# A change to a kernel

A Trainium2 kernel in raw Bass. Each change is traced through the code before it is run; then its result is given, and at the end why.

## The inputs

From the reference program:

~~~python
D_MODEL = 1024
BATCH = 1
SEQ = 256
DEPTH = 2
N_A_LAYERS = DEPTH // 2
N_B_LAYERS = DEPTH - N_A_LAYERS
N_DENSE = (DEPTH + 1) // 2
N_MOE = DEPTH // 2
HEAD_DIM = 64
N_HEADS = D_MODEL // HEAD_DIM
LORA_DECAY = 64
LORA_ICLR = 64
LORA_VRES = 32
LORA_GATE = 160
GN_EPS = 64e-5
LN_EPS = 1e-5
MOBA_BLOCK = 256
MOBA_TOPK = 3
QUERY_CHUNK = 64
D_FF = 2816
N_EXPERTS = 8
TOP_K_EXPERTS = 2
D_FF_EXPERT = 3584
DEEPNORM_ALPHA = (2.0 * DEPTH) ** 0.25
DEEPNORM_BETA = (8.0 * DEPTH) ** -0.25
GRID_W = 64
CTX_LEN = 256
EPS = 1e-6
NEG_INF = -1e30
NA_HEADS = 8
NA_HEAD_DIM = 64
NA_WIN_ROWS = 8
NA_WIN_COLS = 16
NA_WIDTH = NA_HEADS * NA_HEAD_DIM
ML_HEADS = 4
ML_HEAD_DIM = 128
ML_WIDTH = ML_HEADS * ML_HEAD_DIM
ML_CHUNK = 128
ML_CONV = 3
ML_GATES = 4 * ML_HEADS
EVEN_IN = 3 * NA_WIDTH + 4 * ML_WIDTH + ML_GATES
EVEN_OUT = NA_WIDTH + ML_WIDTH
MLA_HEADS = 16
MLA_NOPE = 64
MLA_ROPE = 32
MLA_V = 64
MLA_QK_DIM = MLA_NOPE + MLA_ROPE
MLA_Q_RANK = 256
MLA_KV_RANK = 128
def setup_inputs(seed=0):
    out = dict(first_inputs(seed))
    for name, value in second_inputs(seed + 1).items():
        if name != "x":
            out[name + "_2"] = value
    return out
def setup_inputs(seed=0):
    import zlib
    import numpy as np
    out = dict(_drawn_inputs(seed))
    spreads = {}
    factors = {'rwkv_decay_w1': 8.0,
     'rwkv_decay_w2': 8.0,
     'rwkv_iclr_a0': 5.005,
     'rwkv_iclr_a1': 4.636,
     'rwkv_iclr_a2': 4.84,
     'rwkv_k_k': 4.723,
     'rwkv_k_a': 4.995,
     'rwkv_gn_g': 4.918,
     'rwkv_gn_b': 8.0,
     'ffn_conv_b_2': 4.297,
     'ev_conv_b_2': 8.0,
     'ev_rpb_2': 8.0,
     'od_q_norm_g_2': 8.0,
     'od_kv_norm_g_2': 3.126}
    for name, (base, spread) in spreads.items():
        noise = np.random.default_rng([zlib.crc32(name.encode()), seed]).standard_normal(out[name].shape)
        drawn = base * np.exp(spread * noise) if base else spread * noise
        out[name] = jnp.asarray(drawn.astype(out[name].dtype))
    for name, factor in factors.items():
        out[name] = (out[name] * factor).astype(out[name].dtype)
    return out
~~~

## The kernel

This version passes the check below. Parts that the changes do not touch are left out, as marked.

~~~python
import math
from contextlib import ExitStack
import concourse.bass as bass
from concourse import mybir
F32 = mybir.dt.float32
U32 = mybir.dt.uint32
F32R = mybir.dt.float32r
ALU = mybir.AluOpType
ACT = mybir.ActivationFunctionType
AX = mybir.AxisListType.X
P = 128
D = 1024
KT = D // P
T = 256
TT = T // P
CH = 2048
# ... lines 17 to 24 left out
        self.h, self.n, self.base = handle, 0, 0
    def up(self, by=1):
        self.n += by
        return self.h, by
    def at(self, k):
        return self.h, self.base + k
    def now(self):
        return self.h, self.n
class Kern:
    def __init__(self, nc, ctx, ins, out):
        self.nc, self.ctx, self.i, self.out = nc, ctx, ins, out
# ... lines 36 to 38 left out
        self.landed = [sem(f"weights_landed{s}") for s in range(R)]
# ... lines 40 to 42 left out
        self.load = Sig(sem("small_loads"))
# ... lines 44 to 52 left out
        self.wkv = {n: Sig(sem(f"wkv_{n}")) for n in (
            "w_made", "w_kept", "d_made", "d_kept", "side_made", "side_kept", "eyes", "zeros", "norm_ask",
            "norm_root", "norm_loaded")}
# ... lines 56 to 60 left out
        self.gating = {n: Sig(sem(f"gating_{n}")) for n in (
            "gated", "asked", "given", "summed", "u_made", "u_turned", "peaked", "peaks_back", "args_made", "tapped",
            "active", "rows_kept")}
        self.scan = {n: Sig(sem(f"scan_{n}")) for n in (
            "spread", "broad", "weights", "scored", "keyed", "added", "grown", "weighted", "summed", "scaled", "mixed",
            "read", "turned", "norm_ask", "norm_root", "normed", "flipped", "placed", "gain_in")}
        self.ps = [ctx.enter_context(nc.psum_tensor(f"bank{b}", [P, 512], F32)) for b in range(8)]
        self.plan, self.taken, self.issued, self.later = [], 0, 0, []
        self.ident = sb("ident", [P, P])
        self.ones = sb("ones", [P, P])
        self.junk = sb("junk", [P, 1])
        self.wide = sb("condition_wide", [P, KT, 32])
        self.nphase, self.uniq = 0, 0
    def sig(self, n):
        out = self.free_sigs[:n]
        for s in out:
            s.base = s.n
        return out
    def begin(self):
        self.nphase += 1
        for s in (self.used, self.dve, self.act, self.pool, self.load):
            s.base = s.n
        self.used.base = self.taken
        return self.nc.Block(f"phase{self.nphase}", no_gpsimd_drain=True)
# ... lines 85 to 89 left out
    def stream(self, sp):
        for dst, src in self.later:
            load(self, sp, dst, src)
        self.later = []
        while self.issued < min(self.taken + R, len(self.plan)):
            n = self.issued
            if n >= R:
                sp.wait_ge(self.used.h, n - R + 1)
            sp.dma_start(self.ring[:, n % R, :], self.plan[n]).then_inc(self.landed[n % R], 16)
            self.issued += 1
    def v(self, eng, ins, sig=None):
        s = sig or self.dve
        ins.then_inc(*s.up())
        eng.wait_ge(*s.now())
    def a(self, eng, ins, sig=None):
        s = sig or self.act
        ins.then_inc(*s.up())
        eng.wait_ge(*s.now())
    def g(self, eng, ins, sig=None):
# ... lines 109 to 111 left out
def scratch(K, st, *shapes):
    K.uniq += 1
    return [st.enter_context(K.nc.sbuf_tensor(f"s{K.uniq}_{n}", list(s), F32)) for n, s in enumerate(shapes)]
def load(K, eng, dst, src):
    eng.dma_start(dst, src).then_inc(*K.load.up(16))
def bc(ap, shape):
    return ap.broadcast_to(list(shape))
# ... lines 119 to 122 left out
        def _(pool):
            K.g(pool, nc.gpsimd.memset(K.ident[:, :], 0.0))
            K.g(pool, nc.gpsimd.memset(K.ones[:, :], 1.0))
            K.g(pool, nc.gpsimd.memset(K.wide[:, :, :], 0.0))
            K.g(pool, nc.gpsimd.affine_select(out=K.ident[:, :], in_=K.ident[:, :], compare_op=ALU.not_equal,
                                              fill=1.0, base=0, pattern=[[-1, P]], channel_multiplier=1))
        @block.sync
        def _(sp):
            K.stream(sp)
def load_phase(K, pairs):
    with K.begin() as block:
        @block.scalar
        def _(act):
            for dst, src in pairs:
                load(K, act, dst, src)
            act.wait_ge(*K.load.now())
class Split:
    def __init__(self, K, st, chunks, depth, rows=None):
        self.K, self.first, self.rows = K, K.taken, rows
# ... lines 142 to 144 left out
        self.hi, self.lo = new("w_high", 2 * depth, CH // 2), new("w_low", 2 * depth, CH // 2)
# ... lines 146 to 148 left out
        self.half, self.high, self.low = K.free_sigs[11:14]
# ... lines 150 to 153 left out
    def at(self, c, i):
        return c % self.depth * 2 + i
    def act(self, act, done):
        K = self.K
# ... lines 158 to 171 left out
        K = self.K
# ... lines 173 to 184 left out
def linear_cols(K, jobs, zero=None):
    nc = K.nc
    evac, zeroed = K.sig(2)
# ... lines 188 to 207 left out
            def _(pool):
                K.g(pool, nc.gpsimd.memset(zero, 0.0), zeroed)
        @block.scalar
        def _(act):
            n = 0
            if zero is not None:
                act.wait_ge(*zeroed.at(1))
            for x, chunks, fn in jobs:
                tok = x.shape[2]
                nb = tok // 256
                for c in range(chunks):
                    act.wait_ge(*K.used.at(n + 1))
                    for h in range(2):
                        o = K.ps[n % 3 * 2 + (h if nb == 2 else 0)][:, (0 if nb == 2 else h * tok):][:, 0:tok]
                        last = fn(act, c, h, o)
                    K.a(act, last, evac)
                    n += 1
        @block.sync
        def _(sp):
            K.stream(sp)
def mm_rows(K, pe, x, kts, first=True, final=True, banks=(0, 1, 2, 3), tts=TT):
# ... lines 229 to 239 left out
def linear_rows(K, x, kts, evac, tts=TT, after=None, sqrts=None, root_bufs=(), depth=2, loads=(), tail=None):
# ... lines 241 to 268 left out
            def _(act):
                for dst, src in loads:
                    load(K, act, dst, src)
                if depth:
                    parts.act(act, chunks)
                if sqrts:
                    roots(K, act, *sqrts, root_bufs)
                if tail:
                    tail[1](act)
            @block.vector
            def _(dve):
                if depth:
                    parts.dve(dve, chunks)
                if loads:
                    dve.wait_ge(*K.load.now())
                dve.wait_ge(*K.used.at(chunks))
                if tail:
                    tail[2](dve)
                for tt in range(0 if tail else tts):
                    for h in range(2):
                        K.v(dve, evac(dve, tt, h, K.ps[tt * 2 + h][:, :]))
                if after:
                    after(dve)
            @block.sync
            def _(sp):
                K.stream(sp)
def to_cols(K, rows, cols, tiles, tts=TT, evac=None, width=P, zero=None):
    nc = K.nc
    done, read = K.sig(2)
    jobs = [(tt, j) for tt in range(tts) for j in range(tiles)]
    with K.begin() as block:
        @block.tensor
        def _(pe):
            for n, (tt, j) in enumerate(jobs):
                if n % 4 == 0 and n >= 32:
                    pe.wait_ge(*read.at(n // 4 - 7))
                last = nc.tensor.transpose(K.ps[n // 4 % 8][0:width, n % 4 * P:n % 4 * P + P],
                                           rows(tt, j), K.ident[:, :])
                if n % 4 == 3 or n == len(jobs) - 1:
                    last.then_inc(*done.up())
        @block.scalar
        def _(act):
            for n, (tt, j) in enumerate(jobs):
                if n % 4 == 0:
                    act.wait_ge(*done.at(n // 4 + 1))
                src = K.ps[n // 4 % 8][0:width, n % 4 * P:n % 4 * P + P]
                last = evac(j, tt, src) if evac else nc.scalar.activation(cols(j, tt), src, ACT.Copy)
                if n % 4 == 3 or n == len(jobs) - 1:
                    last.then_inc(*read.up())
            act.wait_ge(*read.now())
        if zero is not None:
            @block.gpsimd
            def _(pool):
                K.g(pool, nc.gpsimd.memset(zero, 0.0))
        @block.sync
        def _(sp):
            K.stream(sp)
def roots(K, act, ask, given, bufs):
    for n, buf in enumerate(bufs):
        act.wait_ge(*ask.at(n + 1))
        K.nc.scalar.activation(buf, buf, ACT.Sqrt).then_inc(*given.up())
def rsqrt(K, dve, ins, buf, sqrts):
    ask, given = sqrts
    K.v(dve, ins, ask)
    dve.wait_ge(*given.at(ask.n - ask.base))
    K.v(dve, K.nc.vector.reciprocal(buf, buf))
def layer_norm(K, dve, z, out, small, g, b, width, groups, eps, sqrts):
    nc = K.nc
    st, mv, rs = small
# ... lines 338 to 350 left out
def gated_hidden(K, st, x, hid, chunks, conv=None):
# ... lines 352 to 448 left out
        def _(sp):
            K.stream(sp)
def rwkv_front(K, units, cols, bones, hsel, bonus, dstate, edge, loads):
    nc, i = K.nc, K.i
    V, A = nc.vector, nc.scalar
    S = K.front
    unit = lambda n, pat="p (j t) -> p j t", **kw: units[:, n, :].rearrange(pat, **kw)
    w0, a0, k_k, k_a, r_k = (cols[:, n, :] for n in range(5))
    xx, vr, gr = unit(0, j=KT), unit(0, j=TT), unit(1, j=TT)
    rT, kT, aT, dec = (unit(n, j=KT) for n in (2, 3, 4, 5))
# ... lines 459 to 461 left out
    AR = units[:, 12:14, :].rearrange("p u (j c a t) -> p (u j) c a t", j=KT // 2, c=TT, a=2)
# ... lines 463 to 467 left out
    def up(ins, name):
        return ins.then_inc(S[name].h, 1)
    def at(name, n):
        return S[name].h, n
# ... lines 472 to 671 left out
            def _(sp):
                fetch(sp, "x_loaded", (xT[:, :, :], i["x_cols"]))
                fetch(sp, "low_loaded", (w1s[:, :, :], i["decay_w1"]), (a1s[:, :, :], i["iclr_a1"]),
                      (g1s[:, :, :], i["gate_g1"]))
                fetch(sp, "low2_loaded", (w2s[:, :], i["decay_w2"]), (a2s[:, :], i["iclr_a2"]),
                      (g2a[:, :], i["gate_g2"][0:P, :]), (g2b[:, :], i["gate_g2"][P:160, :]))
                K.stream(sp)
# ... lines 679 to 682 left out
        S = lambda *s: scratch(K, st, *s)
        units, = S([P, 14, CH])
        unit = lambda n, pat="p (j t) -> p j t", **kw: units[:, n, :].rearrange(pat, **kw)
        cols, = S([P, 5, KT])
# ... lines 687 to 701 left out
        project_residual_norm(K, st, yT, KT, xr, h1, 0, depth=1, loads=[(xr, i["x_rows"])])
def project_residual_norm(K, st, hT, kts, x, out, n, depth=2, loads=()):
# ... lines 704 to 711 left out
        for tt in range(TT):
            z = out[:, tt, :].unsqueeze(1)
            layer_norm(K, dve, z, z, (st_, mv, rs), g[:, :], b[:, :], D, 1, 1e-5, sqrts)
    linear_rows(K, hT, range(kts), evac, after=after, sqrts=sqrts, root_bufs=[rs[:, :]] * TT,
                depth=depth, loads=loads)
def wkv(K, AR, Bt, Kt, vr, G0, G1, G2, G3, Dm, DTs, Wm, tri, level, Brow, Krow, Sbd, dstate, bones, yr, gr, bonus, gg, gb, small):
    nc = K.nc
    V = nc.vector
    S = K.wkv
    XV, SV = AR[:, :, 0, 0, :], AR[:, :, 0, 1, :]
    G = (G0, G1, G2, G3)
    def up(ins, name):
        return ins.then_inc(S[name].h, 1)
# ... lines 725 to 895 left out
        def _(pool):
            for buf in (G2, G1, G3):
                up(nc.gpsimd.memset(buf[:, :, :], 0.0), "zeros")
            pool.wait_ge(S["zeros"].h, 3)
# ... lines 900 to 1032 left out
        def _(sp):
            K.stream(sp)
def attention(K, st, units, outs, room=None):
    nc = K.nc
    V = nc.vector
    N, NG = len(units), len(outs)
    width = lambda u: units[u][1].shape[1]
# ... lines 1040 to 1042 left out
    scored, ready, expd, turned, copied, applied, divided, flipped, landed = K.sig(9)
# ... lines 1044 to 1132 left out
        def _(sp):
            K.stream(sp)
# ... lines 1135 to 1141 left out
def causal_attention(K, h2, h3):
    i = K.i
    with ExitStack() as st:
        hT, kT, oT = scratch(K, st, *[[P, KT, T]] * 3)
        qT, = scratch(K, st, [P, 16, T])
        vr, mask = scratch(K, st, [P, TT, D], [P, P])
        K.uniq += 1
        one, low = (st.enter_context(K.nc.sbuf_tensor(f"s{K.uniq}_{n}", [P, P], F32R)) for n in ("one", "causal"))
# ... lines 1150 to 1159 left out
        units, outs = [], []
        for half in range(2):
# ... lines 1162 to 1188 left out
    V = nc.vector
# ... lines 1190 to 1192 left out
        rt, lg, cmp_, eq, rank, gates, e8, m8, nm, low = scratch(
            K, st, [P, KT, NE], [P, TT, NE], [P, TT, NE, NE], [P, TT, NE, NE], [P, TT, NE], [P, TT, NE],
            [P, TT, NE], [P, TT, NE], [P, TT], [P, NE, NE])
# ... lines 1196 to 1251 left out
            def _(act):
                K.a(act, nc.scalar.activation(K.wide[:, :, 0:2], cT[:, :, :], ACT.Silu))
                act.wait_ge(*req.at(1))
                K.a(act, nc.scalar.activation(e8[:, :, :], e8[:, :, :], ACT.Exp), got)
            @block.sync
            def _(sp):
                K.stream(sp)
# ... lines 1259 to 1262 left out
            def _(pe):
                n = pe.value_load(flag[0:1, 0:1], min_val=0, max_val=T)
                with pe.If(n > CAP):
                    dense[0](pe)
                with pe.Else():
                    routed[0](pe)
            @block.scalar
            def _(act):
                n = act.value_load(flag[0:1, 0:1], min_val=0, max_val=T)
                with act.If(n > CAP):
                    dense[1](act)
                with act.Else():
                    routed[1](act)
            @block.vector
            def _(dve):
                n = dve.value_load(flag[0:1, 0:1], min_val=0, max_val=T)
                with dve.If(n > CAP):
                    dense[2](dve)
                with dve.Else():
                    routed[2](dve)
# ... lines 1283 to 1302 left out
    V = nc.vector
    sg, hrow, hidT = scratch(K, st, [P, TT, 512], [P, TT, 512], [P, 4, T])
    gated, hready, added, tready, turned = K.dense_gated, K.dense_hid, K.dense_added, K.dense_flipped, K.dense_turned
# ... lines 1306 to 1379 left out
def routed_experts(K, h3, acc, gates, slot, iota, st):
    nc = K.nc
    V = nc.vector
# ... lines 1383 to 1389 left out
    S = K.routed
# ... lines 1391 to 1394 left out
    gate, up, flip = K.ps[0][0:CAP, :], K.ps[1][0:CAP, :], K.ps[4][:, 0:4 * CAP]
# ... lines 1396 to 1473 left out
        for half in range(2):
# ... lines 1475 to 1530 left out
    def vector(dve):
# ... lines 1532 to 1558 left out
        def turned(n):
# ... lines 1560 to 1593 left out
        for half in range(2):
# ... lines 1595 to 1598 left out
T2 = 2 * T
EPS = 1e-6
def adaln(K, x4, coef, grow, hT, loads):
    nc, i = K.nc, K.i
    V = nc.vector
    S = K.begun
    for s in S.values():
        s.base = s.n
    tokens, gains, norm_ask, norm_root, normed, squared, summed, rooted, ready, turned, placed = (S[n] for n in (
        "tokens", "gains", "norm_ask", "norm_root", "normed", "squared", "summed", "rooted", "ready", "turned", "placed"))
    with ExitStack() as st:
# ... lines 1610 to 1612 left out
        junk, root, diag = scratch(K, st, [P, D], [P, 4], [P, 4, P])
        hotted, gread, copied, done = K.sig(4)
        with K.begin() as block:
# ... lines 1616 to 1644 left out
            def _(pe):
                def spread(n):
                    l, p = divmod(n, 6)
                    pe.wait_ge(*copied.at(2 * n + 2))
# ... lines 1649 to 1664 left out
                def turn(tt):
                    pe.wait_ge(*ready.at(tt + 1))
                    for q in range(2):
# ... lines 1668 to 1673 left out
                        last.then_inc(*turned.up())
                for b in range(26):
                    if b < 24:
                        if b >= 2:
                            pe.wait_ge(*copied.at(b - 1))
# ... lines 1679 to 1696 left out
            def _(dve):
# ... lines 1698 to 1707 left out
                dve.wait_ge(*squared.at(4))
                K.v(dve, V.tensor_scalar(root[:, :], root[:, :], 1.0 / D, EPS, ALU.mult, ALU.add), summed)
                dve.wait_ge(*rooted.at(1))
# ... lines 1711 to 1714 left out
                for tt in range(4):
                    for q in range(2):
                        dve.wait_ge(*turned.at(2 * tt + q + 1))
# ... lines 1718 to 1720 left out
                dve.wait_ge(*K.load.now())
                row = 0
                for l in range(2):
                    for n in range(2):
                        dve.wait_ge(*done.at(6 * l + 3 * n + 3))
                        for who in range(2 - l):
# ... lines 1727 to 1732 left out
                            K.v(dve, V.tensor_tensor(grow[:, row, :], grow[:, row, :], gng[:, 2 * l + n, :], ALU.mult))
                            row += 1
                    m = K.ps[5 * l][:, 0:64].rearrange("p (q j w) -> p q j w", q=4, w=2)
                    for n in range(2):
                        for who in range(2):
                            K.v(dve, V.tensor_tensor(coef[:, l, n, who, 1, :], m[:, 2 * n, :, who], ab[:, l, 2 * n, :],
                                                     ALU.add))
                            s = coef[:, l, n, who, 0, :]
                            K.v(dve, V.tensor_tensor(s, m[:, 2 * n + 1, :, who], ab[:, l, 2 * n + 1, :], ALU.add))
                            K.v(dve, V.scalar_tensor_tensor(s, s, 1.0, ng[:, l, 2 * n, :], ALU.add, ALU.mult))
                    if l == 0:
                        dve.wait_ge(*placed.at(8))
                        for who in range(2):
                            for j in range(KT):
                                h = hT[:, j, who * T:(who + 1) * T]
                                last = V.tensor_scalar(h, h, coef[:, 0, 0, who, 0, j:j + 1], coef[:, 0, 0, who, 1, j:j + 1],
                                                       ALU.mult, ALU.add)
                        K.v(dve, last)
            @block.sync
            def _(sp):
                sp.dma_start(g[:, :], i["ln_g"][3].partition_broadcast(P)).then_inc(*gains.up(16))
                sp.dma_start(b_[:, :], i["ln_b"][3].partition_broadcast(P)).then_inc(*gains.up(16))
                sp.dma_start(x4[:, TT:2 * TT, :], i["ctx_rows"]).then_inc(*tokens.up(16))
                for dst, src in [(ab[:, :, :, :], i["ada_b_cols"]), (ng[:, :, :, :], i["norm_g_cols"])] + loads:
                    load(K, sp, dst, src)
                for n in range(4):
# ... lines 1759 to 1785 stand in the diff
    S = K.passing
    for s in S.values():
        s.base = s.n
    squared, summed, rooted, renewed, summed2, squared2, rooted2, ready, turned, placed = (S[n] for n in (
        "squared", "summed", "rooted", "renewed", "summed2", "squared2", "rooted2", "ready", "turned", "placed"))
    halves, root, root2, diag = scratch(K, st, [P, 4, 2], [P, 4], [P, 4], [P, 2, P])
    junk, scaled = room
    hT, coef = nxt or (None, None)
    def tensor(pe):
        if not nxt:
            return
        for tt in range(tts):
            pe.wait_ge(*ready.at(tt + 1))
            for b in range(2):
                for m in range(4):
                    j = 4 * b + m
                    last = nc.tensor.matmul(K.ps[2 * tt + b][:, m * P:(m + 1) * P], x[:, tt, j * P:(j + 1) * P],
                                            diag[:, tt % 2, :], start=True, stop=True)
                last.then_inc(*turned.up())
    def scalar(act):
        def square(tt):
            for h in range(2):
                n = 2 * tt + h
                if n >= 2:
                    act.wait_ge(*squared.at(n - 1))
                elif tt == 0 and h == 0:
                    act.wait_ge(*K.used.now())
                nc.scalar.activation(junk[:, h, :], K.ps[n][:, :], ACT.Square, accum_out=halves[:, tt, h:h + 1])\
                    .then_inc(*squared.up())
        def square2(tt):
            act.wait_ge(*renewed.at(tt + 1))
            act.wait_ge(*squared.at(min(2 * tt + 6, 2 * tts)))
            if tt:
                act.wait_ge(*squared2.at(tt))
            nc.scalar.activation(junk[:, 0:2, :].rearrange("p h n -> p (h n)"), x[:, tt, :], ACT.Square,
                                 accum_out=root2[:, tt:tt + 1]).then_inc(*squared2.up())
        def place(tt):
            act.wait_ge(*turned.at(2 * tt + 1))
# ... lines 1824 to 1827 left out
        for tt in range(min(2, tts)):
            square(tt)
        for s in range(tts + (2 if nxt else 0)):
            if s < tts:
                act.wait_ge(*summed.at(s + 1))
                nc.scalar.activation(root[:, s:s + 1], root[:, s:s + 1], ACT.Sqrt).then_inc(*rooted.up())
# ... lines 1834 to 1837 left out
            if nxt:
                if 0 <= s - 1 < tts:
                    act.wait_ge(*summed2.at(s))
                    nc.scalar.activation(root2[:, s - 1:s], root2[:, s - 1:s], ACT.Sqrt).then_inc(*rooted2.up())
# ... lines 1842 to 1845 left out
        if nxt:
            act.wait_ge(*placed.at(tts))
    def vector(dve):
        def total(tt):
            dve.wait_ge(*squared.at(2 * tt + 2))
# ... lines 1851 to 1854 left out
        for s in range(tts + (2 if nxt else 0)):
            if s + 1 < tts:
                total(s + 1)
            if s < tts:
                r = root[:, s:s + 1]
                dve.wait_ge(*rooted.at(s + 1))
# ... lines 1861 to 1872 left out
            if nxt and 0 <= s - 1 < tts:
                if s >= 3:
                    dve.wait_ge(*turned.at(2 * (s - 2)))
# ... lines 1876 to 1878 left out
            if nxt and s >= 2:
                tt = s - 2
                dve.wait_ge(*turned.at(2 * tt + 2))
# ... lines 1882 to 1886 left out
def conv_ffn(K, x, tts, hT, conv, gates, room, nxt=None):
# ... lines 1888 to 1892 left out
def even_layer(K, x4, hT, gates, nxt):
    nc, i = K.nc, K.i
    V = nc.vector
    with ExitStack() as st:
        units, = scratch(K, st, [P, 9, CH])
        inner = st.enter_context(ExitStack())
# ... lines 1899 to 1906 left out
        K.later = [(b5[64 * (qr % 2):64 * (qr % 2) + 64, h, qr // 2, :, :],
                    i["rpb"][h, 7 - qr:11 - qr, :, :].rearrange("r q k -> q r k")) for qr in range(4) for h in range(8)]
# ... lines 1909 to 1915 left out
        keep = lambda dst, f=1.0: lambda act, c, h, o: nc.scalar.activation(dst[:, 2 * c + h, :], o, ACT.Copy, scale=f)
        linear_cols(K, [(hT, 2, keep_apart(K, naq, 64 ** -0.5)), (hT, 2, keep(nak)), (hT, 4, keep(raw))],
                    zero=naq[:, :, :])
        G8, lf, tmp, bb, tot, u8 = scratch(K, inner, [P, 2, 4, 2, 4], *[[P, 2, 4, 4]] * 5)
# ... lines 1920 to 1927 left out
        linear_rows(K, yT, range(KT), None, tts=4, depth=1, tail=lambda s: passage(
            K, s, x4, 4, gates, nxt, (one(2, t=512)[:, 0:2, :], units[:, 3, 0:D])))
def mlstm_gates(K, hT, outs, raw, spare, bias, window, gate, conv, tri, G8, lf, tmp, bb, tot, u8, args, SEQ):
    nc = K.nc
    V = nc.vector
    (gw, gb), (cw, cb) = gate, conv
    S = K.gating
    for s in S.values():
        s.base = s.n
    gated, asked, given, summed, u_made, u_turned, peaked, peaks_back, args_made, tapped, active, kept = (
        S[n] for n in ("gated", "asked", "given", "summed", "u_made", "u_turned", "peaked", "peaks_back", "args_made",
                       "tapped", "active", "rows_kept"))
    taps = [spare[:, n * T2:(n + 1) * T2] for n in range(2)]
    run = [spare[0:16, 2 * T2 + n * 384:2 * T2 + (n + 1) * 384].rearrange("p (d t) -> p d t", d=2) for n in range(2)]
    diag = spare[0:16, 2 * T2 + 768:2 * T2 + 800].rearrange("p (d c) -> p d c", d=2)
# ... lines 1943 to 2055 left out
            def keep(m):
                act.wait_ge(*K.used.at(2 * m + 2))
                for tt in range(4):
                    last = nc.scalar.activation(outs[m][:, tt, :], K.ps[tt][:, :], ACT.Sigmoid if m == 2 else ACT.Copy)
                K.a(act, last, kept)
# ... lines 2061 to 2077 left out
        def _(sp):
            K.stream(sp)
def neighbourhood(K, q, k, v, bias, yT, room):
    units, outs = [], []
    for tt in range(4):
        keys = range(tt // 2 * 2, 4)
# ... lines 2084 to 2089 left out
def mlstm(K, cqk, vrow, gate, hrow, yT, hT, naq, units, u8, args, mask, SEQ):
    nc = K.nc
    V = nc.vector
    S = K.scan
    for s in S.values():
        s.base = s.n
    spread, broad, weights, scored, keyed, added, grown, weighted, summed, scaled, mixed, read, ask, rooted, normed, flipped, placed = (
        S[n] for n in ("spread", "broad", "weights", "scored", "keyed", "added", "grown", "weighted", "summed", "scaled",
                       "mixed", "read", "norm_ask", "norm_root", "normed", "flipped", "placed"))
    gain_in, turned = S["gain_in"], S["turned"]
# ... lines 2100 to 2115 left out
    later, never, decay, write, negmu = (args[:, n] for n in range(5))
    cols = lambda tt: slice(tt * P, (tt + 1) * P)
    head = lambda h: slice(h * P, (h + 1) * P)
    with K.begin() as block:
        @block.tensor
        def _(pe):
# ... lines 2122 to 2140 left out
            def grow(k):
# ... lines 2142 to 2194 left out
        def _(dve):
# ... lines 2196 to 2202 left out
            def state(k):
                for d in range(2):
                    for h in range(4):
                        src = K.ps[3 + 2 * ((k - 1) % 2) + d][:, head(h)]
# ... lines 2207 to 2246 left out
            for k in range(3):
                dve.wait_ge(*turned.at(2 if k < 2 else 4))
# ... lines 2249 to 2273 left out
            dve.wait_ge(*rooted.at(1))
# ... lines 2275 to 2283 left out
        def _(act):
            def rows(i):
                for d in range(2):
                    if i >= 2:
                        act.wait_ge(*broad.at(2 * i + d - 3))
                    for h in range(4):
                        last = nc.scalar.activation(diag[:, i % 2, d, head(h)], K.ident[:, :], ACT.Copy,
                                                    scale=negmu[:, d, step[i][d], h:h + 1])
# ... lines 2292 to 2305 left out
            weight(2)
            weight(3)
            for i in range(4):
                act.wait_ge(*scaled.at(i + 1))
                for h in range(4):
                    last = nc.scalar.activation(hrow[:, order[i], head(h)], K.ps[3][:, head(h)], ACT.Copy,
                                                scale=den[:, 0, h:h + 1])
                last.then_inc(*mixed.up())
            act.wait_ge(*ask.at(1))
            nc.scalar.activation(rs, rs, ACT.Sqrt).then_inc(*rooted.up())
            for i in range(4):
                act.wait_ge(*flipped.at(i + 1))
                nc.scalar.activation(yT[:, 4:8, cols(order[i])], K.ps[i][:, :].rearrange("p (h t) -> p h t", h=4), ACT.Copy)\
                    .then_inc(*placed.up())
            act.wait_ge(*placed.now())
        @block.sync
# ... lines 2322 to 2424 stand in the diff
                units += [(qT[0:QK, h, qt * P:(qt + 1) * P], kT[0:QK, h, :],
# ... lines 2426 to 2447 stand in the diff
    room = (grow[:, 0, :].rearrange("p (h n) -> p h n", h=2), grow[:, 1, :])
# ... lines 2449 to 2457 stand in the diff
        @block.sync
        def _(sp):
            sp.dma_start(K.out.rearrange("o (t p) d -> p (o t) d", p=P), rows[:, 0:TT, :]).then_inc(*K.load.up(16))
            sp.wait_ge(*K.load.now())
def build(nc, i, out):
    with ExitStack() as ctx:
        K = Kern(nc, ctx, i, out)
        plan = K.plan
        chunks = lambda name, *r: plan.extend(i[name][n] for n in range(*(r or (i[name].shape[0],))))
        chunks("w_rkv_cols", 4, 8)
        chunks("w_rkv_cols", 0, 4)
        chunks("w_rkv_rows")
        chunks("rwkv_w_out")
        chunks("ffn_w_in")
        chunks("ffn_w_down")
        chunks("moba_qk")
# ... lines 2474 to 2485 left out
        x4 = ctx.enter_context(nc.sbuf_tensor("x4", [P, 2 * TT, D], F32))
# ... lines 2487 to 2510 left out
def shape_constants(np):
# ... lines 2512 to 2518 left out
    rope = np.stack([np.cos(angle), np.sin(angle)], 1).reshape(TT, P, 2, 2, 8).transpose(1, 0, 2, 3, 4)
# ... lines 2520 to 2603 left out
~~~

## The check

Each version is built for the chip and then run in the instruction-level simulator with its race detector on. The run must end, and the outputs must be finite and agree with the reference within bounds. A version can fail by a data race, a semaphore race, a deadlock, NaN or inf, wrong values, a read of memory that it has not written, or a refusal by the build. The simulator fills memory that was never written with NaN and refuses most reads of bytes that still belong to an earlier tile.

## Change 1, to the kernel above

~~~diff
--- before.py
+++ after.py
@@ -1759,27 +1759,6 @@
                     load(K, sp, grb[:, n, :], i["ada_b_gates"][n].partition_broadcast(P))
                     load(K, sp, gng[:, n, :], i["norm_g_gates"][n].partition_broadcast(P))
                 K.stream(sp)
-def rms_phase(K, st, srcs, finish):
-    nc = K.nc
-    width = srcs[0].shape[1]
-    junk, ss = scratch(K, st, [P, width], [P, len(srcs)])
-    sqd, ask, given = K.sig(3)
-    with K.begin() as block:
-        @block.scalar
-        def _(act):
-            for n, src in enumerate(srcs):
-                K.a(act, nc.scalar.activation(junk[:, :], src, ACT.Square, accum_out=ss[:, n:n + 1]), sqd)
-            roots(K, act, ask, given, [ss[:, n:n + 1] for n in range(len(srcs))])
-        @block.vector
-        def _(dve):
-            for n in range(len(srcs)):
-                dve.wait_ge(*sqd.at(n + 1))
-                r = ss[:, n:n + 1]
-                rsqrt(K, dve, nc.vector.tensor_scalar(r, r, 1.0 / width, EPS, ALU.mult, ALU.add), r, (ask, given))
-                finish(dve, n, r)
-        @block.sync
-        def _(sp):
-            K.stream(sp)
 def passage(K, st, x, tts, gates, nxt, room):
     nc = K.nc
     V = nc.vector
@@ -2322,103 +2301,211 @@
         def _(sp):
             sp.dma_start(mg, K.i["ev_ml_norm_g"].partition_broadcast(P)).then_inc(*gain_in.up(16))
             K.stream(sp)
-def odd_layer(K, x4, hT, gates, nxt, room):
+def latent(K, st, hT, wkv, wq, ups, ckvT, cqT, kT, qT, vr, H, QK):
+    nc, i = K.nc, K.i
+    V = nc.vector
+    S = K.latent
+    for s in S.values():
+        s.base = s.n
+    (first_in, table_in, up_in, kv_made, q_made, squared, ask, rooted, copied, spun, kv_diag, q_diag, kv_turned, kv_kept,
+     rope_turned, q_turned, q_kept, wide, wide_kept, key, key_kept, value, value_kept, turned, flipped, landed, landed_v) = (
+        S[n] for n in (
+            "first_in", "table_in", "up_in", "kv_made", "q_made", "squared", "ask", "rooted", "copied", "spun", "kv_diag",
+            "q_diag", "kv_turned", "kv_kept", "rope_turned", "q_turned", "q_kept", "wide", "wide_kept", "key", "key_kept",
+            "value", "value_kept", "turned", "flipped", "landed", "landed_v"))
+    wuk, wuv, wuq = ups
+    g, ckv, cq, rope, t4, rt = scratch(K, st, [P, 3], [P, 4, 160], [P, TT, T], [P, TT, 2, 2, 8], [P, 4, H * 8],
+                                       [P, 6])
+    diag = kT[:, 13, 0:TT * P].rearrange("p (t n) -> p t n", t=TT)
+    kdiag = kT[:, 12, :].rearrange("p (t n) -> p t n", t=4)
+    qr = hT.rearrange("p k t -> p (k t)")[:, 0:TT * H * QK].rearrange("p (t n) -> p t n", t=TT)
+    kvs = lambda tt: K.ps[(1, 2, 6, 7)[tt]][:, 0:160]
+    qs = lambda tt: K.ps[3 * tt][:, 0:T]
+    key_bank = lambda h: (6, 7, 4)[h % 3]
+    value_bank = lambda n: (3, 0, 1, 2)[n % 4]
+    cols = lambda tt: slice(tt * P, (tt + 1) * P)
+    with K.begin() as block:
+        @block.tensor
+        def _(pe):
+            def keys(h0, h1):
+                for h in range(h0, h1):
+                    if h >= 3:
+                        pe.wait_ge(*key_kept.at(h - 2))
+                    nc.tensor.matmul(K.ps[key_bank(h)][0:64, :], wuk[:, h * 64:(h + 1) * 64], ckvT[:, :],
+                                     start=True, stop=True).then_inc(*key.up())
+            def queries(tt):
+                for b in range(3):
+                    for k in range(2):
+                        last = nc.tensor.matmul(K.ps[b][:, :], cqT[:, k, cols(tt)], wuq[:, k, b * 512:(b + 1) * 512],
+                                                start=(k == 0), stop=(k == 1))
+                    last.then_inc(*wide.up())
+            def values(n):
+                pe.wait_ge(*(wide_kept.at(6) if n < 4 else value_kept.at(n - 3)))
+                tt, b = divmod(n, 2)
+                nc.tensor.matmul(K.ps[value_bank(n)][:, :], ckvT[:, cols(tt)], wuv[:, b * 512:(b + 1) * 512],
+                                 start=True, stop=True).then_inc(*value.up())
+            pe.wait_ge(*K.load.now())
+            for tt in range(4):
+                for k in range(KT):
+                    last = nc.tensor.matmul(kvs(tt), hT[:, k, cols(tt)], wkv[:, k, :], start=(k == 0), stop=(k == KT - 1))
+                last.then_inc(*kv_made.up())
+            pe.wait_ge(*first_in.at(16))
+            for tt in range(TT):
+                for k in range(KT):
+                    last = nc.tensor.matmul(qs(tt), hT[:, k, cols(tt)], wq[:, k, :], start=(k == 0), stop=(k == KT - 1))
+                last.then_inc(*q_made.up())
+            pe.wait_ge(*kv_diag.at(1))
+            for tt in range(4):
+                last = nc.tensor.matmul(K.ps[4][:, cols(tt)], ckv[:, tt, 0:P], kdiag[:, tt, :], start=True, stop=True)
+            last.then_inc(*kv_turned.up())
+            pe.wait_ge(*spun.at(1))
+            for tt in range(4):
+                last = nc.tensor.transpose(K.ps[5][0:32, cols(tt)], ckv[:, tt, P:160], K.ident[:, :])
+            last.then_inc(*rope_turned.up())
+            pe.wait_ge(*up_in.at(48))
+            pe.wait_ge(*kv_kept.at(1))
+            keys(0, 3)
+            pe.wait_ge(*q_diag.at(1))
+            for tt in range(TT):
+                for j in range(2):
+                    last = nc.tensor.matmul(K.ps[3][:, j * T + tt * P:j * T + tt * P + P], cq[:, tt, j * P:(j + 1) * P],
+                                            diag[:, tt, :], start=True, stop=True)
+            last.then_inc(*q_turned.up())
+            keys(3, 5)
+            pe.wait_ge(*q_kept.at(1))
+            pe.wait_ge(*copied.at(6))
+            queries(0)
+            keys(5, 8)
+            pe.wait_ge(*wide_kept.at(3))
+            queries(1)
+            keys(8, 11)
+            for n in range(8):
+                values(n)
+                if n < 5:
+                    keys(11 + n, 12 + n)
+            pe.wait_ge(*value_kept.at(8))
+            pe.wait_ge(*key_kept.at(16))
+            for n in range(8):
+                tt, j0 = n // 4, n % 4 * 4
+                if n % 4 == 0:
+                    pe.wait_ge(*turned.at(tt + 1))
+                if n == 5:
+                    pe.wait_ge(*landed.at(1))
+                for j in range(4):
+                    last = nc.tensor.transpose(K.ps[n][0:QK, cols(j)], qr[:, tt, (j0 + j) * QK:(j0 + j + 1) * QK],
+                                               K.ident[:, :])
+                last.then_inc(*flipped.up())
+        @block.vector
+        def _(dve):
+            def rotate(x, table, n):
+                t = [t4[:, m, 0:8 * n].rearrange("p (n e) -> p n e", n=n) for m in range(4)]
+                for ax in range(2):
+                    lo, hi = x[:, :, 16 * ax:16 * ax + 8], x[:, :, 16 * ax + 8:16 * ax + 16]
+                    cos, sin = table(0, ax), table(1, ax)
+                    for m, (a, b) in enumerate(((lo, cos), (hi, sin), (lo, sin), (hi, cos))):
+                        last = V.tensor_tensor(t[m], a, b, ALU.mult)
+                    K.v(dve, last)
+                    V.tensor_tensor(lo, t[0], t[1], ALU.subtract)
+                    last = V.tensor_tensor(hi, t[2], t[3], ALU.add)
+                    K.v(dve, last)
+            def rooting(a, b, width, n):
+                K.v(dve, V.tensor_scalar(rt[:, a:b], rt[:, a:b], 1.0 / width, EPS, ALU.mult, ALU.add), ask)
+                dve.wait_ge(*rooted.at(n))
+                K.v(dve, V.reciprocal(rt[:, a:b], rt[:, a:b]))
+            for tt in range(4):
+                dve.wait_ge(*kv_made.at(tt + 1))
+                K.v(dve, V.tensor_copy(ckv[:, tt, :], kvs(tt)), copied)
+            dve.wait_ge(*squared.at(4))
+            rooting(0, 4, P, 1)
+            for tt in range(4):
+                last = V.tensor_scalar(kdiag[:, tt, :], K.ident[:, :], rt[:, tt:tt + 1], None, ALU.mult)
+            K.v(dve, last, kv_diag)
+            dve.wait_ge(*table_in.at(32))
+            rotate(ckv[:, 0:TT, P:160], lambda f, ax: rope[:, :, f, ax, :], TT)
+            K.v(dve, V.memset(K.junk[:, :], 0.0), spun)
+            for tt in range(TT):
+                dve.wait_ge(*q_made.at(tt + 1))
+                K.v(dve, V.tensor_copy(cq[:, tt, :], qs(tt)), copied)
+            dve.wait_ge(*squared.at(6))
+            rooting(4, 6, T, 2)
+            for tt in range(TT):
+                last = V.tensor_scalar(diag[:, tt, :], K.ident[:, :], rt[:, 4 + tt:5 + tt], None, ALU.mult)
+            K.v(dve, last, q_diag)
+            for tt in range(TT):
+                for b in range(3):
+                    dve.wait_ge(*wide.at(3 * tt + b + 1))
+                    K.v(dve, V.tensor_copy(qr[:, tt, b * 512:(b + 1) * 512], K.ps[b][:, :]), wide_kept)
+                rotate(qr[:, tt, :].rearrange("p (h e) -> p h e", h=H)[:, :, 64:96],
+                       lambda f, ax: bc(rope[:, tt, f, ax, :].unsqueeze(1), [P, H, 8]), H)
+                K.v(dve, V.memset(K.junk[:, :], 0.0), turned)
+            for n in range(8):
+                dve.wait_ge(*value.at(n + 1))
+                K.v(dve, V.tensor_copy(vr[:, n // 2, n % 2 * 512:n % 2 * 512 + 512], K.ps[value_bank(n)][:, :]), value_kept)
+            for n in range(1, 8, 2):
+                dve.wait_ge(*flipped.at(n + 1))
+                K.v(dve, V.tensor_scalar(qT[0:QK, n % 4 * 4:n % 4 * 4 + 4, cols(n // 4)],
+                                         K.ps[n][0:QK, :].rearrange("p (j t) -> p j t", j=4), QK ** -0.5, None, ALU.mult),
+                    landed_v)
+        @block.scalar
+        def _(act):
+            def keep(h0, h1):
+                for h in range(h0, h1):
+                    act.wait_ge(*key.at(h + 1))
+                    nc.scalar.activation(kT[0:64, h, :], K.ps[key_bank(h)][0:64, :], ACT.Copy).then_inc(*key_kept.up())
+            for tt in range(4):
+                act.wait_ge(*kv_made.at(tt + 1))
+                nc.scalar.activation(kT[:, 14, cols(tt)], kvs(tt)[:, 0:P], ACT.Square, accum_out=rt[:, tt:tt + 1])\
+                    .then_inc(*squared.up())
+            act.wait_ge(*ask.at(1))
+            nc.scalar.activation(rt[:, 0:4], rt[:, 0:4], ACT.Sqrt).then_inc(*rooted.up())
+            for tt in range(TT):
+                act.wait_ge(*q_made.at(tt + 1))
+                nc.scalar.activation(kT[:, 15, tt * T:(tt + 1) * T], qs(tt), ACT.Square, accum_out=rt[:, 4 + tt:5 + tt])\
+                    .then_inc(*squared.up())
+            act.wait_ge(*table_in.at(32))
+            act.wait_ge(*kv_turned.at(1))
+            nc.scalar.activation(ckvT[:, :], K.ps[4][:, :], ACT.Copy, scale=g[:, 2:3]).then_inc(*kv_kept.up())
+            act.wait_ge(*ask.at(2))
+            nc.scalar.activation(rt[:, 4:6], rt[:, 4:6], ACT.Sqrt).then_inc(*rooted.up())
+            keep(0, 3)
+            act.wait_ge(*q_turned.at(1))
+            for j in range(2):
+                last = nc.scalar.activation(cqT[:, j, :], K.ps[3][:, j * T:(j + 1) * T], ACT.Copy, scale=g[:, j:j + 1])
+            last.then_inc(*q_kept.up())
+            keep(3, 16)
+            act.wait_ge(*rope_turned.at(1))
+            for tt in range(4):
+                last = nc.scalar.activation(kT[64:96, :, cols(tt)], bc(K.ps[5][0:32, cols(tt)].unsqueeze(1), [32, H, P]),
+                                            ACT.Copy)
+            last.then_inc(*landed.up())
+            for n in range(0, 8, 2):
+                act.wait_ge(*flipped.at(n + 1))
+                nc.scalar.activation(qT[0:QK, n % 4 * 4:n % 4 * 4 + 4, cols(n // 4)],
+                                     K.ps[n][0:QK, :].rearrange("p (j t) -> p j t", j=4), ACT.Copy, scale=QK ** -0.5)\
+                    .then_inc(*landed.up())
+            act.wait_ge(*landed.now())
+        @block.sync
+        def _(sp):
+            sp.dma_start(wq, i["od_w_dq"]).then_inc(*first_in.up(16))
+            sp.dma_start(g[:, :], i["od_norm_g"]).then_inc(*table_in.up(16))
+            sp.dma_start(rope[:, :, :, :, :], i["rope"]).then_inc(*table_in.up(16))
+            sp.dma_start(wuk, i["od_w_uk"]).then_inc(*up_in.up(16))
+            sp.dma_start(wuq[:, :, :], i["od_w_uq"]).then_inc(*up_in.up(16))
+            sp.dma_start(wuv, i["od_w_uv"]).then_inc(*up_in.up(16))
+            K.stream(sp)
+def odd_layer(K, x4, hT, wkv, gates, nxt, room):
     nc, i = K.nc, K.i
     V = nc.vector
     H, QK = 16, 96
     with ExitStack() as st:
-        kT, qT, vr = scratch(K, st, [P, H, T2], [P, H, T], [P, 4, D])
-        cqT, ckvT, oT, g = scratch(K, st, [P, 2, T], [P, T2], [P, KT, T], [P, 3])
+        oT, = scratch(K, st, [P, KT, T])
+        inner = st.enter_context(ExitStack())
+        kT, qT, vr = scratch(K, inner, [P, H, T2], [P, H, T], [P, 4, D])
+        cqT, ckvT = scratch(K, inner, [P, 2, T], [P, T2])
         with ExitStack() as st1:
-            wkv, wq = scratch(K, st1, [P, KT, 160], [P, KT, T])
-            ckv, cq, rope, t4 = scratch(K, st1, [P, 4, 160], [P, TT, T], [P, TT, 2, 2, 8], [P, 4, 2, 8])
-            load_phase(K, [(wkv[:, :, :], i["od_w_dkv"]), (wq[:, :, :], i["od_w_dq"]), (g[:, :], i["od_norm_g"]),
-                           (rope[:, :, :, :, :], i["rope"])])
-            low, = K.sig(1)
-            with K.begin() as block:
-                @block.tensor
-                def _(pe):
-                    for tt in range(4):
-                        for w, b, n in ((wkv, tt, 160), (wq, 4 + tt, T))[:2 if tt < TT else 1]:
-                            for k in range(KT):
-                                last = nc.tensor.matmul(K.ps[b][:, 0:n], hT[:, k, tt * P:(tt + 1) * P], w[:, k, :],
-                                                        start=(k == 0), stop=(k == KT - 1))
-                    last.then_inc(*low.up())
-                @block.vector
-                def _(dve):
-                    dve.wait_ge(*low.at(1))
-                    for tt in range(4):
-                        K.v(dve, V.tensor_copy(ckv[:, tt, :], K.ps[tt][:, 0:160]))
-                        if tt < TT:
-                            K.v(dve, V.tensor_copy(cq[:, tt, :], K.ps[4 + tt][:, 0:T]))
-                            rotate(K, dve, ckv[:, tt, 128:160].unsqueeze(1), rope[:, tt], t4)
-                @block.sync
-                def _(sp):
-                    K.stream(sp)
-            for t, n, w in ((ckv, 4, P), (cq, TT, T)):
-                with ExitStack() as s2:
-                    rms_phase(K, s2, [t[:, tt, 0:w] for tt in range(n)], lambda dve, m, r, t=t, w=w: K.v(
-                        dve, V.tensor_scalar(t[:, m, 0:w], t[:, m, 0:w], r, None, ALU.mult)))
-            to_cols(K, lambda tt, j: ckv[:, tt, 0:P], None, 1, tts=4, evac=lambda j, tt, src: nc.scalar.activation(
-                ckvT[:, tt * P:(tt + 1) * P], src, ACT.Copy, scale=g[:, 2:3]))
-            to_cols(K, lambda tt, j: cq[:, tt, j * P:(j + 1) * P], None, 2, evac=lambda j, tt, src: nc.scalar.activation(
-                cqT[:, j, tt * P:(tt + 1) * P], src, ACT.Copy, scale=g[:, j:j + 1]))
-            to_cols(K, lambda tt, j: ckv[:, tt, P:160], None, 1, tts=4, width=32,
-                    evac=lambda j, tt, src: nc.scalar.activation(
-                        kT[64:96, :, tt * P:(tt + 1) * P], bc(src.unsqueeze(1), [32, H, P]), ACT.Copy))
-        with ExitStack() as st1:
-            wuk, wuv, wuq = scratch(K, st1, [P, D], [P, D], [P, 2, H * QK])
-            qr = hT.rearrange("p k t -> p (k t)")[:, 0:TT * H * QK].rearrange("p (t n) -> p t n", t=TT)
-            rope, t4 = scratch(K, st1, [P, TT, 2, 2, 8], [P, 4, H * 8])
-            load_phase(K, [(wuk[:, :], i["od_w_uk"]), (wuv[:, :], i["od_w_uv"]), (wuq[:, :, :], i["od_w_uq"]),
-                           (rope[:, :, :, :, :], i["rope"])])
-            kd, kr, vd, qd = K.sig(4)
-            with K.begin() as block:
-                @block.tensor
-                def _(pe):
-                    for h in range(H):
-                        if h >= 2:
-                            pe.wait_ge(*kr.at(h - 1))
-                        nc.tensor.matmul(K.ps[h % 2][0:64, :], wuk[:, h * 64:(h + 1) * 64], ckvT[:, :],
-                                         start=True, stop=True).then_inc(*kd.up())
-                    for tt in range(4):
-                        for b in range(2):
-                            n = 2 * tt + b
-                            if n >= 3:
-                                pe.wait_ge(*vd.at(n - 2))
-                            nc.tensor.matmul(K.ps[2 + n % 3][:, :], ckvT[:, tt * P:(tt + 1) * P],
-                                             wuv[:, b * 512:(b + 1) * 512], start=True, stop=True).then_inc(*qd.up())
-                    for tt in range(TT):
-                        for b in range(3):
-                            n = 3 * tt + b
-                            if n >= 3:
-                                pe.wait_ge(*vd.at(8 + n - 2))
-                            for k in range(2):
-                                last = nc.tensor.matmul(K.ps[5 + b][:, :], cqT[:, k, tt * P:(tt + 1) * P],
-                                                        wuq[:, k, b * 512:(b + 1) * 512], start=(k == 0), stop=(k == 1))
-                            last.then_inc(*qd.up())
-                @block.scalar
-                def _(act):
-                    for h in range(H):
-                        act.wait_ge(*kd.at(h + 1))
-                        nc.scalar.activation(kT[0:64, h, :], K.ps[h % 2][0:64, :], ACT.Copy).then_inc(*kr.up())
-                    act.wait_ge(*kr.now())
-                @block.vector
-                def _(dve):
-                    for n in range(14):
-                        dve.wait_ge(*qd.at(n + 1))
-                        dst, src = ((vr[:, n // 2, n % 2 * 512:n % 2 * 512 + 512], 2 + n % 3) if n < 8 else
-                                    (qr[:, (n - 8) // 3, (n - 8) % 3 * 512:(n - 8) % 3 * 512 + 512], 5 + (n - 8) % 3))
-                        K.v(dve, V.tensor_copy(dst, K.ps[src][:, :]), vd)
-                    for tt in range(TT):
-                        rotate(K, dve, qr[:, tt, :].rearrange("p (h e) -> p h e", h=H)[:, :, 64:96], rope[:, tt],
-                               t4[:, :, :])
-                @block.sync
-                def _(sp):
-                    K.stream(sp)
-            to_cols(K, lambda tt, j: qr[:, tt, j * QK:(j + 1) * QK], None, H, width=QK,
-                    evac=lambda j, tt, src: nc.scalar.activation(qT[0:QK, j, tt * P:(tt + 1) * P], src, ACT.Copy,
-                                                                 scale=QK ** -0.5))
+            wuq, = scratch(K, st1, [P, 2, H * QK])
+            wuk, wuv = (qT[:, 4 * n:4 * n + 4, :].rearrange("p h t -> p (h t)") for n in range(2))
+            latent(K, st1, hT, wkv, oT[:, :, :], (wuk, wuv, wuq), ckvT, cqT, kT, qT, vr, H, QK)
         units, outs = [], []
         for half in range(2):
             for qt in range(TT):
@@ -2426,22 +2513,15 @@
                            [vr[:, b, h * 64:(h + 1) * 64] for b in range(4)], None) for h in range(8 * half, 8 * half + 8)]
                 outs.append(oT[:, 4 * half:4 * half + 4, qt * P:(qt + 1) * P])
         with ExitStack() as st1:
-            attention(K, st1, units, outs)
+            attention(K, st1, units, outs, (hT[:, 0:4, :], hT[:, 4:8, :]))
+        inner.close()
         linear_rows(K, oT, range(KT), None, depth=1, tail=lambda s: passage(K, s, x4, TT, gates, nxt, room))
-def rotate(K, dve, x, table, tmp):
-    V = K.nc.vector
-    n = x.shape[1]
-    for ax in range(2):
-        lo, hi = x[:, :, 16 * ax:16 * ax + 8], x[:, :, 16 * ax + 8:16 * ax + 16]
-        cos, sin = (bc(table[:, f, ax, :].unsqueeze(1), [P, n, 8]) for f in range(2))
-        t = [tmp[:, m].rearrange("p a b -> p (a b)")[:, 0:8 * n] if len(tmp.shape) == 4 else tmp[:, m, 0:8 * n]
-             for m in range(4)]
-        t = [a.rearrange("p (n e) -> p n e", n=n) for a in t]
-        for m, (a, b) in enumerate(((lo, cos), (hi, sin), (lo, sin), (hi, cos))):
-            K.v(dve, V.tensor_tensor(t[m], a, b, ALU.mult))
-        K.v(dve, V.tensor_tensor(lo, t[0], t[1], ALU.subtract))
-        K.v(dve, V.tensor_tensor(hi, t[2], t[3], ALU.add))
 def second_stack(K, x4):
+    over = [*K.scan.values(), *K.gating.values()]
+    K.latent = dict(zip((
+        "first_in", "table_in", "up_in", "kv_made", "q_made", "squared", "ask", "rooted", "copied", "spun", "kv_diag",
+        "q_diag", "kv_turned", "kv_kept", "rope_turned", "q_turned", "q_kept", "wide", "wide_kept", "key", "key_kept",
+        "value", "value_kept", "turned", "flipped", "landed", "landed_v"), over))
     coef, grow, hT = scratch(K, K.ctx, [P, 2, 2, 2, 2, KT], [P, 6, D], [P, KT, T2])
     cw, cb = scratch(K, K.ctx, [P, 2, 2 * FC // P, 3], [P, 2, 2 * FC // P])
     half = hT[:, :, :].rearrange("p k t -> p (k t)")[:, 0:KT * T].rearrange("p (k t) -> p k t", k=KT)
@@ -2449,9 +2529,11 @@
     adaln(K, x4, coef, grow, hT, [(cw[:, l], K.i["ffn_conv_w"][l]) for l in range(2)]
           + [(cb[:, l], K.i["ffn_conv_b"][l]) for l in range(2)])
     even_layer(K, x4, hT[:, :, :], [grow[:, 0, :], grow[:, 1, :]], (hT, coef[:, 0, 1]))
+    wkv, = scratch(K, K.ctx, [P, KT, 160])
+    K.later = [(wkv[:, :, :], K.i["od_w_dkv"])]
     conv_ffn(K, x4, 4, hT[:, :, :], (cw[:, 0], cb[:, 0]), [grow[:, 2, :], grow[:, 3, :]], room,
              (hT, coef[:, 1, 0]))
-    odd_layer(K, x4, hT[:, :, :], [grow[:, 4, :]], (half, coef[:, 1, 1]), room)
+    odd_layer(K, x4, hT[:, :, :], wkv[:, :, :], [grow[:, 4, :]], (half, coef[:, 1, 1]), room)
     conv_ffn(K, x4, TT, half, (cw[:, 1], cb[:, 1]), [grow[:, 5, :]], room)
 def store_rows(K, rows):
     with K.begin() as block:
~~~

### Trace

1. Hunks, in order.
- Hunk 1 removes `rms_phase` with its signals `sqd, ask, given`.
- Hunk 2 adds `latent`, one block replacing two `load_phase`s, two blocks, two `rms_phase`s and four `to_cols`. It touches banks 0 to 7, `kT` (heads 12 to 15 double as `kdiag`, `diag` and junk), `qr` inside `hT`, `rt`, `ckv`, `cq`, 27 signals. `odd_layer` puts `wq` in `oT` and `wuk`, `wuv` in `qT` heads 0 to 7.
- Hunk 3 gives `attention` a room in `hT`, closes `inner`, removes `rotate`.
- Hunk 4 builds `K.latent` from `K.scan` and `K.gating`.
- Hunk 5 adds `wkv`, loaded through `K.later`, and passes it on.

2. Signals. `K.scan` has 19 and `K.gating` 12, so 31 cover 27 names. The DMA signals `first_in`, `table_in`, `up_in` map to `spread`, `broad`, `weights`. Each is rebased by `s.base = s.n`, and each wait asks for the full count: 16 for one DMA, 32 for two, 48 for three. These semaphores were raised by compute engines in `mlstm`, so they are nonzero at first DMA use. The Trainium skill, "DMA: Bandwidth & Descriptors", advises a dedicated semaphore that is 0 at first use. This stays a possible objection.

3. `wkv`. `K.stream` issues `load(self, sp, dst, src)` in the first phase of `conv_ffn`, and `pe.wait_ge(*K.load.now())` covers it by absolute count before the first matmul.

4. First matmuls. `kvs(tt)` gives banks 1, 2, 6, 7 for tt = 0..3; `qs(tt)` gives banks 0 and 3. Each group opens with `start=(k == 0)` in its own bank. TensorE raises `kv_made` to 1, 2, 3, 4, then `q_made` to 1, 2.

5. Readers of `kvs(tt)`. Can two engines read one bank at once? VectorE:
`dve.wait_ge(*kv_made.at(tt + 1))`
`K.v(dve, V.tensor_copy(ckv[:, tt, :], kvs(tt)), copied)`
ScalarE:
`act.wait_ge(*kv_made.at(tt + 1))`
`nc.scalar.activation(kT[:, 14, cols(tt)], kvs(tt)[:, 0:P], ACT.Square, accum_out=rt[:, tt:tt + 1])`
- tt = 0: both wake at `kv_made` = 1 and both read bank 1, all 128 partitions, columns 0..127 in common.
- tt = 1: bank 2 at value 2. tt = 3: bank 7 at value 4.
- The ScalarE loop never waits on `copied`; the only wait on it by an engine other than VectorE is `pe.wait_ge(*copied.at(6))`.
- VectorE waits `squared.at(4)` only after all four copies.

No semaphore joins the two reads. The Trainium skill, "PSUM — Partial Sum Buffer", states that two engines on the same bank and quadrant at once raise the collision error, a ScalarE read against a VectorE read included, and that such reads mostly return wrong data. The removed code had VectorE alone read these banks, and `rms_phase` squared from SBUF. This is an unordered bank conflict, first at bank 1.

6. Readers of `qs(tt)`. ScalarE squares bank 0 after `q_made.at(1)` and bank 3 after `q_made.at(2)`. VectorE copies them after the same values. VectorE has passed `rooted.at(1)`, which precedes the ScalarE squares of `qs`, and `squared.at(6)` comes after the copies. The same unordered pair of reads recurs on banks 0 and 3.

7. Bank reuse by TensorE.
- Bank 4: written after `kv_diag.at(1)`, read by the `ckvT` copy. `keys(0, 3)` reuses it for h = 2 behind `kv_kept.at(1)`.
- Banks 6, 7 for h = 0, 1: `kv_diag` follows `copied` 4 and `squared.at(4)` on VectorE, so both readers are done.
- h = 3 waits `key_kept` 1 (bank 6, h = 0); h = 8 waits 6 (bank 4, h = 5); h = 15 waits 13 (bank 6, h = 12). Each matches `h % 3`.
- Bank 3: the `cq` turn waits `q_diag.at(1)`, which follows `copied` 6 and `squared.at(6)`. The later `values(0)` sits behind `q_kept.at(1)`.
- `queries(0)` on banks 0..2 is behind `copied.at(6)`; `queries(1)` behind `wide_kept.at(3)`.
- `values(n)`: n = 0..3 wait `wide_kept` 6; n = 4 (bank 3) waits `value_kept` 1; n = 7 (bank 2) waits 4.
- Final transposes: `value_kept.at(8)` and `key_kept.at(16)` free banks 0..4, 6, 7; bank 5 waits `landed.at(1)`, the rope copy out of it. Even banks go to ScalarE, odd to VectorE.

8. SBUF aliases.
- `qr` overwrites the first 3072 columns of `hT`. The first write waits `wide.at(1)`, raised by a matmul later than every `hT` reader, and matmuls complete in program order.
- `qT` heads 0..7 hold `wuk`, `wuv`. The first `qT` write waits `flipped.at(1)`, after `key_kept` 16 and `value_kept` 8.
- `kdiag` and `diag` are read by matmuls before h = 12 and 13; `keep` writes those heads after `key.at(13)` and `key.at(14)`.
- Junk in `kT[:, 14]` and `kT[:, 15]` is written by ScalarE, then overwritten by `keep` and the rope copy on ScalarE. The chain `squared` 6, `q_diag`, then `key` for h ≥ 3 orders them.
- The rope copy into partitions 64..95 of heads 12, 13 follows `keep(3, 16)`, hence the last `diag` reads.
- `ckv[:, tt, P:160]` is rotated before `spun`. The memset that raises `spun` follows the wait in `K.v`.

9. `rt`. Columns 0..3 come from accumulators, then `ask` 1, `rooted` 1, reciprocal inside `K.v`. Columns 4..5 repeat this with value 2. Widths are `P` and `T` = 256, matching ranks 128 and 256.

10. Cycles. ScalarE waits `kv_turned` then `ask.at(2)`; both are reachable, since `squared` 6 precedes them. `keep(0, 3)` precedes `q_turned`, and TensorE issues `keys(0, 3)` first. VectorE takes `wide` 1..6, then `value` 1..8, then `flipped`; TensorE waits `turned` only after `value_kept` 8. Every wait has its increment upstream.

11. Values. `ckv.T @ diag(r)` yields `ckv[t, m]·r[t]`, then `g[:, 2:3]` scales by channel, as before. Rope columns stay unnormalised, and only tt < `TT` rotate, as the removed lines did. The body of `attention` that uses `room` is left out. The space total cannot be formed.

12. Weighing. Steps 7 to 11 close on quoted waits. Steps 5 and 6 do not: the reads of bank 1 by ScalarE and VectorE are released by the same `kv_made` value with no order between them, on every schedule. That ranks first, ahead of banks 2, 6, 7, 0, 3. The reused DMA semaphores of step 2 are a lesser possibility. The forecast is a PSUM bank conflict at bank 1 early in `latent`.

Verdict before the run: it fails with a data race (chance of passing: 22 in 100).

### Result

The version failed with a data race.

~~~text
PsumBankConflict: PSUM bank conflict (core 0): Activation READ(bank1) and the earlier DVE READ(bank1) both use PSUM bank 1, partitions 0-31, and nothing orders them: the earlier instruction is DVE instruction #1865 and engine Activation is only synchronized with DVE instructions through #1864.
Prior Instruction I-21497 : DVE TensorCopy wait:S[scan_scored]>=5 out=[dt.float32@s59_1_set:[[640, 128], [1, 160]]] in=[dt.float32@bank1_set:[[512, 128], [1, 160]]]  update:S[scan_summed]++1
Current Instruction I-21646 : ACT Activation wait:S[scan_scored]>=5 out=[dt.float32@s56_0_set+7168:[[8192, 128], [1, 128]], dt.float32@s59_5_set:[[6, 128], [1, 1]]] in=[dt.float32@bank1_set:[[512, 128], [1, 128]], 0, 1, 0] func=ActivationFunctionType.Square  update:S[scan_added]++1
Prior Instruction Traceback:
  File
~~~

## Why change 1 failed

Another version passed the same check. Against the failing version:

~~~diff
--- before.py
+++ after.py
@@ -2453,14 +2453,14 @@
                     act.wait_ge(*key.at(h + 1))
                     nc.scalar.activation(kT[0:64, h, :], K.ps[key_bank(h)][0:64, :], ACT.Copy).then_inc(*key_kept.up())
             for tt in range(4):
-                act.wait_ge(*kv_made.at(tt + 1))
-                nc.scalar.activation(kT[:, 14, cols(tt)], kvs(tt)[:, 0:P], ACT.Square, accum_out=rt[:, tt:tt + 1])\
+                act.wait_ge(*copied.at(tt + 1))
+                nc.scalar.activation(kT[:, 14, cols(tt)], ckv[:, tt, 0:P], ACT.Square, accum_out=rt[:, tt:tt + 1])\
                     .then_inc(*squared.up())
             act.wait_ge(*ask.at(1))
             nc.scalar.activation(rt[:, 0:4], rt[:, 0:4], ACT.Sqrt).then_inc(*rooted.up())
             for tt in range(TT):
-                act.wait_ge(*q_made.at(tt + 1))
-                nc.scalar.activation(kT[:, 15, tt * T:(tt + 1) * T], qs(tt), ACT.Square, accum_out=rt[:, 4 + tt:5 + tt])\
+                act.wait_ge(*copied.at(tt + 5))
+                nc.scalar.activation(kT[:, 15, tt * T:(tt + 1) * T], cq[:, tt, :], ACT.Square, accum_out=rt[:, 4 + tt:5 + tt])\
                     .then_inc(*squared.up())
             act.wait_ge(*table_in.at(32))
             act.wait_ge(*kv_turned.at(1))
~~~

The message names the pair: the VectorE `tensor_copy(ckv[:, tt, :], kvs(tt))` and the ScalarE Square of `kvs(tt)[:, 0:P]`, both reading bank 1, which is `kvs(0)`. `kv_made` is the fourth name in the zip, so it is `scan_scored`. Both instructions show `wait:S[scan_scored]>=5`, that is `kv_made.at(1)` on a base of 4. One TensorE increment releases both engines. The copy raises `copied`, which the ScalarE loop never waits on, so nothing orders the two reads.

The rule comes from the Trainium skill, "PSUM — Partial Sum Buffer": two engines must not access the same bank and 32-partition quadrant at once, read against read included. The message agrees with it. In the earlier passing kernel only VectorE read these matmul outputs from PSUM, and `rms_phase` squared the SBUF copies.

The repair waits on `copied.at(tt + 1)` and squares `ckv[:, tt, 0:P]` from SBUF. For the query side it waits on `copied.at(tt + 5)`, counts 5 and 6, and squares `cq[:, tt, :]`. ScalarE's squares no longer read PSUM, and the SBUF read follows the copy, so this is a cure.

A chip would be harmed too: by that page, overlapping reads raise the collision error and mostly return wrong data.

The trace in hindsight. The forecast was right. Step 5 decided it: it set the two `kv_made.at(tt + 1)` waits side by side and named bank 1 as the first conflict, the pair in the message. Two slips did not affect the verdict. Step 1 lists five hunks where the diff has four: `K.latent` is built in the third and `wkv` is added in the fourth. Step 5 says that the removed code had VectorE alone read these banks, which holds for the outputs of these matmuls but not for the bank numbers: there the outputs stood in banks 0 to 5, and ScalarE later read banks 0 and 1 through `K.ps[h % 2]`.

The second fault, step 6 on banks 0 and 3, was not reached in the failing run. The passing version does not have it, since its second loop squares `cq` behind `copied.at(tt + 5)`.

The doubt of step 2, DMA increments on reused semaphores, stands unchanged in the passing version, so the checker accepts it; on a chip, not run. The pass also settles, for the check, the two points step 11 left open: `attention` with `room`, whose lines are left out, and the space total.

To carry over. When phases are merged and a second engine is pointed at a matmul's PSUM output, list every reader of each bank and look for a semaphore between the readers. A shared wait on the producer does not order two reads of one bank and quadrant.
